# A change to a kernel

A Trainium2 kernel in raw Bass. Each change is traced through the code before it is run; then its result is given, and at the end why.

## The inputs

From the reference program:

~~~python
D_MODEL = 1024
BATCH = 1
SEQ = 512
DEPTH = 1
CHUNK = 64
MIX_WIDTH = D_MODEL
ATTN_WIDTH = MIX_WIDTH // 2
ATTN_HEAD_DIM = 64
ATTN_HEADS = ATTN_WIDTH // ATTN_HEAD_DIM
ATTN_KV_HEADS = max(1, ATTN_HEADS // 4)
ATTN_GROUP = ATTN_HEADS // ATTN_KV_HEADS
WINDOW = 128
WIN_CHUNKS = WINDOW // CHUNK
DN_WIDTH = MIX_WIDTH - ATTN_WIDTH
DN_HEAD_DIM = 128
DN_HEADS = DN_WIDTH // DN_HEAD_DIM
DN_CONV_WIDTH = 4
N_EXPERTS = 32
TOP_K = 4
D_FF = D_MODEL
SWIGLU_LIMIT = 7.0
SWIGLU_ALPHA = 1.702
MOE_BLOCK = 128
NORM_EPS = 1e-6
IN_SIZES = (ATTN_HEADS * ATTN_HEAD_DIM, ATTN_KV_HEADS * ATTN_HEAD_DIM, ATTN_KV_HEADS * ATTN_HEAD_DIM,
            DN_WIDTH, DN_WIDTH, DN_WIDTH, DN_WIDTH, DN_HEADS, DN_HEADS)
IN_WIDTH = sum(IN_SIZES)
IN_SPLITS = tuple(int(s) for s in np.cumsum(IN_SIZES)[:-1])
kernel_name = "hybrid_swa_sink_gdn_moe_block"
_drawn_inputs = setup_inputs
def setup_inputs(seed: int = 0) -> dict:
    key = jax.random.key(seed)
    ks = jax.random.split(key, 18)
    f32 = jnp.float32
    L = DEPTH
    nrm = lambda k, s: jax.random.normal(k, s, f32)
    x = nrm(ks[0], (BATCH, SEQ, D_MODEL))
    norm_mix_w = 1.0 + 0.02 * nrm(ks[1], (L, D_MODEL))
    w_in = nrm(ks[2], (L, D_MODEL, IN_WIDTH)) * D_MODEL ** -0.5
    attn_q_norm_w = 1.0 + 0.02 * nrm(ks[3], (L, ATTN_HEAD_DIM))
    attn_k_norm_w = 1.0 + 0.02 * nrm(ks[4], (L, ATTN_HEAD_DIM))
    attn_sinks = 0.5 * nrm(ks[5], (L, ATTN_HEADS))
    dn_conv_w = nrm(ks[6], (L, DN_CONV_WIDTH, 3 * DN_WIDTH)) * DN_CONV_WIDTH ** -0.5
    dn_a_log = jnp.log(jax.random.uniform(ks[7], (L, DN_HEADS), f32, 1.0, 16.0))
    dt = jnp.exp(jax.random.uniform(ks[8], (L, DN_HEADS), f32, math.log(1e-3), math.log(1e-1)))
    dn_dt_bias = dt + jnp.log(-jnp.expm1(-dt))
    dn_out_norm_w = 1.0 + 0.02 * nrm(ks[9], (L, DN_HEAD_DIM))
    w_out = nrm(ks[10], (L, MIX_WIDTH, D_MODEL)) * MIX_WIDTH ** -0.5
    norm_ffn_w = 1.0 + 0.02 * nrm(ks[11], (L, D_MODEL))
    router_w = nrm(ks[12], (L, D_MODEL, N_EXPERTS)) * D_MODEL ** -0.5
    router_b = 0.01 * nrm(ks[13], (L, N_EXPERTS))
    expert_w_gate_up = nrm(ks[14], (L, N_EXPERTS, D_MODEL, 2 * D_FF)) * D_MODEL ** -0.5
    expert_b_gate_up = 0.01 * nrm(ks[15], (L, N_EXPERTS, 2 * D_FF))
    expert_w_down = nrm(ks[16], (L, N_EXPERTS, D_FF, D_MODEL)) * D_FF ** -0.5
    expert_b_down = 0.01 * nrm(ks[17], (L, N_EXPERTS, D_MODEL))
    return {"x": x, "norm_mix_w": norm_mix_w, "w_in": w_in, "attn_q_norm_w": attn_q_norm_w,
            "attn_k_norm_w": attn_k_norm_w, "attn_sinks": attn_sinks, "dn_conv_w": dn_conv_w,
            "dn_a_log": dn_a_log, "dn_dt_bias": dn_dt_bias, "dn_out_norm_w": dn_out_norm_w,
            "w_out": w_out, "norm_ffn_w": norm_ffn_w, "router_w": router_w, "router_b": router_b,
            "expert_w_gate_up": expert_w_gate_up, "expert_b_gate_up": expert_b_gate_up,
            "expert_w_down": expert_w_down, "expert_b_down": expert_b_down}
def setup_inputs(seed=0):
    import zlib
    import numpy as np
    out = dict(_drawn_inputs(seed))
    spreads = {}
    factors = {'attn_q_norm_w': 5.147,
     'attn_k_norm_w': 6.252,
     'attn_sinks': 8.0,
     'expert_b_gate_up': 8.0,
     'expert_b_down': 8.0,
     'dn_out_norm_w': 2.697,
     'router_b': 3.101}
    for name, (base, spread) in spreads.items():
        noise = np.random.default_rng([zlib.crc32(name.encode()), seed]).standard_normal(out[name].shape)
        drawn = base * np.exp(spread * noise) if base else spread * noise
        out[name] = __import__('jax').numpy.asarray(drawn.astype(out[name].dtype))
    for name, factor in factors.items():
        out[name] = (out[name] * factor).astype(out[name].dtype)
    return out
~~~

## The kernel

This version passes the check below. Parts that the changes do not touch are left out, as marked.

~~~python
from contextlib import ExitStack
import numpy as np
import concourse.bass as bass
from concourse import mybir
from concourse.alu_op_type import AluOpType as ALU
ACT = mybir.ActivationFunctionType
AX = mybir.AxisListType
F32 = mybir.dt.float32
I32 = mybir.dt.int32
U32 = mybir.dt.uint32
P = 128
D = 1024
S = 512
NT = S // P
KD = D // P
HA, DH, KV = 8, 64, 2
HP = HA // KV
CH = 64
NCH = S // CH
HD = 4
NE, TOPK = 32, 4
EPS = 1e-6
BT = 32
MAXB = S * TOPK // BT + NE
QW = 256
ROWS = S * 4
PAD_ROW = ROWS
NC = QW // 32
LIMIT, ALPHA = 7.0, 1.702
SLABS = [(0, 256), (256, 256), (512, 256), (2304, 260), (2564, 260)] + [(768 + 256 * i, 256) for i in range(6)]
SLABW = 260
NSL = 3
TOKU = 5 * NT
CHU = 12
LEVELS = [2, 4, 8, 16, 32, 64]
def hybrid_block(nc, x, norm_mix_w, w_in, qn_w, kn_w, sinks, conv_w, a_log, dt_bias, out_norm_w, w_out,
                 norm_ffn_w, router_w, router_b, w_gu, b_gu, w_dn, b_dn, out):
    ctx = ExitStack()
    with ctx:
        def sb(name, cols, dt=F32):
            return ctx.enter_context(nc.sbuf_tensor(name, [P, cols], dt))
        sems = {}
        def S_(name):
            if name not in sems:
                sems[name] = ctx.enter_context(nc.semaphore(name))
            return sems[name]
        acc_d = out.rearrange("t (j n) -> (t j) n", j=4)
        hn_d = nc.dram_tensor("hn_scratch", (ROWS, QW), F32).ap()
        WE = [sb("W0", 24576), sb("W1", 24576)]
        W0, W1 = WE
        GUW = [w[:, 0:16384].rearrange("p (k n) -> p k n", k=KD) for w in WE]
        DNW = [w[:, 16384:24576].rearrange("p (k n) -> p k n", k=KD) for w in WE]
        ident = sb("ident", P)
        XG = sb("XG", QW)
        XT = sb("XT", 2 * P)
        GU = sb("GU", 2 * QW)
        SIG = sb("SIG", QW)
        AT = sb("AT", 2 * P)
        Y = sb("Y", QW)
        BGU = [sb("BGU0", 2 * QW), sb("BGU1", 2 * QW)]
        BDN = [sb("BDN0", QW), sb("BDN1", QW)]
        IDX = sb("IDX", MAXB + 1, U32)
        IDXC = sb("IDXC", 2, U32)
        IDXS = sb("IDXS", 1, U32)
        LASTB = sb("LASTB", NE + 1, I32)
        GATE = sb("GATE", 4 * TOPK)
        SM = sb("SM", 416)
        def small(at, n):
            return SM[:, at:at + n]
        SSX, RSX = small(0, 4), small(4, 4)
        SSA, RNA = small(8, 40), small(48, 40)
        MXS, MNEG, ESK, DEN, RDEN = [small(88 + 4 * i, 4) for i in range(5)]
        SKT = small(108, 4)
        KWT = small(112, 64)
        AL, DTB = small(176, 4), small(180, 4)
        GV, SPT, SPM = small(184, 16), small(200, 16), small(216, 16)
        BETA = small(232, 16)
        GC, GLC = small(248, 16), small(264, 16)
        NGC = small(200, 16)
        EG, EGD, EGL = small(280, 16), small(296, 16), small(312, 16)
        SSQ, RSQ = small(328, 32), small(360, 32)
        SSO, RSO = small(392, 16), small(392, 16)
        SSH, RSH = small(408, 4), small(412, 4)
        FWT = small(112, KD)
        X = W0[:, 0:4096].rearrange("p (t n) -> p t n", t=NT)
        CV = [W0[:, 512 * i:512 * i + 512] for i in range(2)]
        SG = [W0[:, 1024 + 512 * i:1536 + 512 * i] for i in range(2)]
        ST = [W0[:, 2048 + 512 * i:2560 + 512 * i] for i in range(2)]
        SGZ = [W0[:, 3072:3584], W0[:, 3584:4096]]
        UT = W0[:, 4096:8192].rearrange("p (k n) -> p k n", k=KD)
        SL = [W0[:, 8192 + i * KD * SLABW:8192 + (i + 1) * KD * SLABW].rearrange("p (k n) -> p k n", k=KD) for i in range(NSL)]
        AQ = W0[:, 14432:17504].rearrange("p (t n) -> p t n", t=NT)
        QNT = W0[:, 17504:19552].rearrange("p (c h q) -> p c h q", c=NCH, h=HP)
        KNT = W0[:, 19552:20064]
        AVS = W0[:, 20064:20448].rearrange("p (i n) -> p i n", i=3)
        MSK = [W0[:, 20480 + P * i:20608 + P * i] for i in range(7)]
        TRIU = W0[:, 21376:21504]
        ONES = W0[:, 21504:21632]
        NEGM = W0[:, 21632:21760]
        STATE = W0[:, 21760:22272]
        WO1 = W0[:, 16384:20480].rearrange("p (k n) -> p k n", k=4)
        QTM, KTM, VTM = [W1[:, 2048 * i:2048 * i + 2048].rearrange("p (t h n) -> p t h n", t=NT, h=HD)
                         for i in range(3)]
        OB = W1[:, 4096:6144].rearrange("p (t n) -> p t n", t=NT)
        WO0 = W1[:, 0:4096].rearrange("p (k n) -> p k n", k=4)
        DZ = W1[:, 6144:8224].rearrange("p (t n) -> p t n", t=NT)
        CAT = W1[:, 20480:24576].rearrange("p (k n) -> p k n", k=KD)
        def slot(i, c):
            if c >= 2:
                at = 512 * (2 * i + c - 2)
                return W0[:, at:at + 512]
            n = 2 * i + c
            return W1[:, 8224 + 512 * n:8736 + 512 * n] if n < 23 else W0[:, 22272 + 512 * (n - 23):22784 + 512 * (n - 23)]
        names = ["KH", "KB", "QN", "QE", "KBEG", "KTE", "VB", "KHT", "KBT", "QET", "QNT", "DEC", "LT"]
        B = [{n: slot(i, c) for i, n in enumerate(names)} for c in range(NT)]
        for b in B:
            b.update(INT=b["KH"], CT=b["KB"], P1=b["QN"], USOL=b["QE"], U=b["KHT"], T=b["KBT"], WT=b["QNT"], VN=b["DEC"])
        STATES = [STATE, B[0]["T"]]
        QNB = [W1[:, 8224 + 640 * i:8864 + 640 * i] for i in range(2)]
        PB = [W1[:, 9504 + 512 * i:10016 + 512 * i] for i in range(2)]
        PT = W1[:, 10528:11040]
        SQA = W1[:, 11040:11680]
        NW = W1[:, 11680:12704]
        CWR = W1[0:48, 12704:12832]
        CW = W0[:, 23808:23856]
        ZNW = W0[:, 23856:23984]
        SQD = SGZ
        HNT = [W1[:, 4096 + D * i:4096 + D * i + D].rearrange("p (k n) -> p k n", k=KD) for i in range(2)]
        HN = [W1[:, 6144 + D * i:6144 + D * i + D] for i in range(2)]
        H = [W1[:, at:at + D] for at in (9216, 10240, 11264, 8192)]
        FW = W0[:, 22272:23296]
        RW = W0[:, 23296:23552].rearrange("p (k n) -> p k n", k=KD)
        RB = W0[:, 23552:23584]
        LG = W0[:, 23584:23712].rearrange("p (t n) -> p t n", t=NT)
        MX8 = W0[:, 23712:23744].rearrange("p (t n) -> p t n", t=NT)
        MI8 = W0[:, 23744:23776].bitcast(U32).rearrange("p (t n) -> p t n", t=NT)
        MIF = W0[:, 23776:23808].rearrange("p (t n) -> p t n", t=NT)
        RT = W0[:, 20480:22272]
        OH = RT[:, 0:512].rearrange("p (t k e) -> p t k e", t=NT, k=TOPK)
        MASK = RT[:, 512:640].rearrange("p (t e) -> p t e", t=NT)
        IO32 = RT[:, 640:672]
        IOB = RT[:, 800:800 + MAXB + 1]
        ONE32 = RT[:, 900:932]
        STRU = RT[:, 932:1060]
        ONER = RT[:, 1060:1188]
        TOKM = RT[:, 1188:1192]
        PJ, PM4 = RT[:, 1192:1193], RT[:, 1193:1194]
        PJI, PMI = RT[:, 1194:1195].bitcast(I32), RT[:, 1195:1196].bitcast(I32)
        LPAD = RT[:, 1428:1428 + MAXB + 1]
        RK, TPOS, BLK = [RT[:, 1196 + 16 * i:1212 + 16 * i] for i in range(3)]
        RKI = RT[:, 1276:1292].bitcast(I32)
        NBF, BEF, BSF = [RT[:, 1292 + 32 * i:1324 + 32 * i] for i in range(3)]
        NBI = RT[:, 1388:1420].bitcast(I32)
        GSUM, GREC = RT[:, 1420:1424], RT[:, 1424:1428]
        MSUM = RT[:, 1556:1620].rearrange("p (t e) -> p t e", t=2)
        BASE = RT[:, 1620:1748].rearrange("p (t e) -> p t e", t=NT)
        LISTS = W1[:, 20480:24576]
        OHB = LISTS[:, 0:512].rearrange("p (t k e) -> p t k e", t=NT, k=TOPK)
        B1 = LISTS[:, 0:NT * TOPK * (MAXB + 1)].rearrange("p (t k b) -> p t k b", t=NT, k=TOPK)
        EQ, T1, TG = [LISTS[:, 1552 + 512 * i:2064 + 512 * i].rearrange("p (t k m) -> p t k m", t=NT, k=TOPK) for i in range(3)]
        L4, G4 = [LISTS[0:MAXB + 1, 3088 + P * i:3216 + P * i] for i in range(2)]
        GATEB = ident[:, 0:MAXB + 1]
        XGV = XG[:, :].rearrange("p (f c) -> p c f", c=NC)
        XTV = XT[:, :].rearrange("p (c f) -> p c f", c=NC)
        ACTV = GU[:, 0:QW].rearrange("p (f c) -> p c f", c=NC)
        ATV = AT[:, :].rearrange("p (c f) -> p c f", c=NC)
        PS = [ctx.enter_context(nc.psum_tensor(f"PS{i}", [P, 512], F32))[:, :] for i in range(4)]
        PSC = ctx.enter_context(nc.psum_tensor("PSC", [P, 2, 512], F32))
        PS += [PSC[:, 0, :], PSC[:, 1, :]]
        PS += [ctx.enter_context(nc.psum_tensor(f"PS{i}", [P, 512], F32))[:, :] for i in (6, 7)]
        PA = PS[0:2]
        TA, TB, AO, XP = PS[2], PS[3], PS[6], PS[7]
        RANKS = PS[6][:, 0:NT * NE].rearrange("p (t e) -> p t e", t=NT)
        COUNT = PS[7][:, 0:NE]
        LISTP, GATEP = PS[3][:, 0:MAXB + 1], PS[2][:, 0:MAXB + 1]
        LGP = [PS[5][:, 0:NE], PS[4][:, 0:NE]]
        GPS, DPS, RPS = PS[0], PS[1][:, 0:QW], PS[6][:, 0:P]
        def bc(v, n):
            a = v.shape[1]
            return v.rearrange("p (a o) -> p a o", o=1).to_broadcast([P, a, n])
        def bm(v, a):
            return v.rearrange("p (o n) -> p o n", o=1).to_broadcast([v.shape[0], a, v.shape[1]])
        def h4(v):
            return v.rearrange("p (h n) -> p h n", h=HD)
        def even(v, lv):
            return v.rearrange("p (h b two s) -> p h b two s", h=HD, two=2, s=LEVELS[lv])[:, :, :, 0, :]
        def compact(v, lv):
            return v[:, 0:HD * P // 2].rearrange("p (h b s) -> p h b s", h=HD, s=LEVELS[lv])
        def within(i, most, why):
            return i if isinstance(i, int) else nc.s_assert_within(i, 0, most, skip_runtime_bounds_check_because=why)
        block = ctx.enter_context(nc.Block())
        def rep(v, n=P):
            return v.partition_broadcast(n)
        NORM_AT = {6: (0,), 7: (1,), 8: (2,), 9: (3, 4), 10: (5, 6, 7)}
        EARLY = 11
        @block.sync
        def _(sp):
            def biases(e, p):
                sp.dma_start(BGU[p][0:P:32, :].rearrange("p (g n) -> p g n", g=2),
                             b_gu[e].rearrange("(g j n) -> j g n", g=2, j=4)).then_inc(S_(f"bias_in{p}"), 16)
                sp.dma_start(BDN[p][0:P:32, :], b_dn[e].rearrange("(j n) -> j n", j=4)).then_inc(S_(f"bias_in{p}"), 16)
            def gu_part(e, p, parts, through=None):
                for q in parts:
                    if through is not None:
                        sp.wait_ge(S_(f"gu_read{q}" if q < 3 else "gu_ps"), through)
                    sp.dma_start(GUW[p][:, 2 * q:2 * q + 2, :],
                                 w_gu[e].rearrange("(p k) n -> p k n", p=P)[:, 2 * q:2 * q + 2, :]).then_inc(S_(f"gu_in{p}{q}"), 16)
            def dn_part(e, p, parts, through=None):
                for q in parts:
                    if through is not None:
                        sp.wait_ge(S_("dn_read"), through) if q == 0 else sp.wait_ge(S_("d_ps"), through + 1)
                    sp.dma_start(DNW[p][:, 4 * q:4 * q + 4, :],
                                 w_dn[e].rearrange("(p k) n -> p k n", p=P)[:, 4 * q:4 * q + 4, :]).then_inc(S_(f"dn_in{p}{q}"), 16)
            def small_parameters():
                sp.dma_start(KWT, rep(kn_w)).then_inc(S_("par_in"), 16)
                sp.dma_start(SIG[:, 0:64], rep(qn_w)).then_inc(S_("par_in"), 16)
                for half in range(2):
                    sp.dma_start(SKT[64 * half:64 * half + 64, :],
                                sinks.rearrange("(g two) -> two g", two=2)[half].partition_broadcast(64),
                                allow_slow_non_contiguous=True).then_inc(S_("par_in"), 16)
                sp.dma_start(AL, rep(a_log)).then_inc(S_("par_in"), 16)
                sp.dma_start(DTB, rep(dt_bias)).then_inc(S_("par_in"), 16)
                sp.dma_start(ZNW, rep(out_norm_w)).then_inc(S_("par_in"), 16)
                sp.dma_start(CWR, conv_w.rearrange("j (t c) -> (j t) c", c=P)).then_inc(S_("par_in"), 16)
            for t in range(NT):
                sp.dma_start(X[:, t, :], x[t * P:(t + 1) * P, :]).then_inc(S_(f"x_in{t}"), 16)
                if t == 0:
                    sp.dma_start(NW, rep(norm_mix_w)).then_inc(S_("nw_in"), 16)
            for n, (c0, w) in enumerate(SLABS):
                if n == NSL:
                    small_parameters()
                if n >= NSL:
                    sp.wait_ge(S_("slab_used"), n - NSL + 1)
                sp.dma_start(SL[n % NSL][:, :, 0:w],
                             w_in.rearrange("(k p) n -> p k n", p=P)[:, :, c0:c0 + w]).then_inc(S_(f"slab_in{n % NSL}"), 16)
                if n == 3:
                    sp.wait_ge(S_("tok_evac"), 3 * NT)
                    for i in range(3):
                        sp.dma_start(AVS[0:64, i, :], AQ[64:P, i, 640:768]).then_inc(S_("avs_in"), 16)
                        sp.dma_start(AVS[64:P, i, :], AQ[0:64, i + 1, 640:768]).then_inc(S_("avs_in"), 16)
            sp.wait_ge(S_("att_out"), NCH)
            wo_v = w_out[512:1024, :].rearrange("(k p) n -> p k n", p=P)
            sp.dma_start(WO1, wo_v).then_inc(S_("wo_in"), 16)
            sp.wait_ge(S_("qn_ready"), NT)
            sp.wait_ge(S_("vb_ready"), NT)
            for kv in range(KV):
                sp.dma_start(WO0[kv * 64:kv * 64 + 64, :, :],
                             w_out[kv * 256:kv * 256 + 256, :].rearrange("(h d) n -> d h n", h=HP)).then_inc(S_("wo_in"), 16)
            sp.wait_ge(S_("kv_ps"), 2)
            sp.wait_ge(S_("o_ps"), 2)
            for t in range(NT - 1):
                sp.dma_start(H[t], x[t * P:(t + 1) * P, :]).then_inc(S_("res_in"), 16)
            sp.wait_ge(S_("dn_out"), 2)
            sp.dma_start(FW, rep(norm_ffn_w)).then_inc(S_("res_in"), 16)
            sp.dma_start(RW, router_w.rearrange("(k p) n -> p k n", p=P)).then_inc(S_("res_in"), 16)
            sp.dma_start(RB, rep(router_b)).then_inc(S_("res_in"), 16)
            sp.dma_start(FWT, norm_ffn_w.rearrange("(k p) -> p k", p=P), allow_slow_non_contiguous=True).then_inc(S_("res_in"), 16)
            sp.wait_ge(S_("dn_out"), NT)
            sp.dma_start(H[NT - 1], x[(NT - 1) * P:, :]).then_inc(S_("res_in"), 16)
            for q in range(4):
                sp.dma_start(GUW[0][:, 2 * q:2 * q + 2, :],
                             w_gu[0].rearrange("(p k) n -> p k n", p=P)[:, 2 * q:2 * q + 2, :]).then_inc(S_(f"gu_in0{q}"), 16)
            def residual_out(t):
                sp.wait_ge(S_("h_add"), 2 * t + 2)
                sp.dma_start(out[t * P:(t + 1) * P, :], H[t]).then_inc(S_("h_out"), 16)
            def normed_out(t):
                sp.wait_ge(S_("hn_ready"), t + 1)
                sp.dma_start(hn_d[t * 512:(t + 1) * 512, :].rearrange("(p j) n -> p (j n)", j=4), HN[t % 2]).then_inc(S_(f"hn_out{t % 2}"), 16)
            gu_part(1, 1, [3])
            dn_part(1, 1, [0])
            sp.wait_ge(S_("bias_zeros"), 4)
            biases(0, 0)
            for t in range(NT - 1):
                residual_out(t)
                normed_out(t)
            sp.wait_ge(S_("outproj"), 2 * NT)
            dn_part(0, 0, [0])
            gu_part(1, 1, [0])
            residual_out(NT - 1)
            normed_out(NT - 1)
            sp.wait_ge(S_("h_out"), 16 * NT)
            sp.wait_ge(S_("ht_ps"), 2 * NT)
            gu_part(1, 1, [2])
            sp.wait_ge(S_("hn_out0"), 16 * NT // 2)
            sp.wait_ge(S_("hn_out1"), 16 * NT // 2)
            sp.wait_ge(S_("lg_ps"), NT)
            gu_part(1, 1, [1])
            sp.wait_ge(S_("lists_done"), 2)
            sp.wait_ge(S_("gathered"), 16)
            dn_part(0, 0, [1])
            biases(1, 1)
            dn_part(1, 1, [1])
            def reload(e, p):
                through = sp.value_load(LASTB[0:1, bass.ds(e - 2, 1)], min_val=0, max_val=MAXB - 1) + 1
                gu_part(e, p, range(4), through)
                dn_part(e, p, range(2), through)
                sp.wait_ge(S_("y_free"), e - 1)
                biases(e, p)
            with sp.Fori(1, NE // 2) as r:
                reload(2 * r, 0)
                reload(2 * r + 1, 1)
            nb = sp.value_load(LASTB[0:1, NE - 1:NE], min_val=NE - 1, max_val=MAXB - 1) + 1
            sp.wait_ge(S_("scattered"), nb * 16)
            sp.sem_inc(S_("sp_passed"), 1)
        @block.gpsimd
        def _(g):
            g.memset(XG[:, :], 0.0).then_inc(S_("xg_zeroed"), 1)
            g.memset(ident[:, :], 0.0).then_inc(S_("p_a"), 1)
            g.memset(ONES, 1.0).then_inc(S_("ones"), 1)
            for b in BGU + BDN:
                g.memset(b[:, :], 0.0).then_inc(S_("bias_zeros"), 1)
            g.memset(TRIU, 1.0).then_inc(S_("p_a"), 1)
            g.memset(NEGM, 0.0).then_inc(S_("p_a"), 1)
            g.wait_ge(S_("p_a"), 3)
            g.affine_select(out=ident[:, :], in_=ident[:, :], compare_op=ALU.not_equal, fill=1.0, base=0,
                            pattern=[[-1, P]], channel_multiplier=1).then_inc(S_("ident"), 1)
            g.affine_select(out=TRIU, in_=TRIU, compare_op=ALU.is_ge, fill=0.0, base=0,
                            pattern=[[1, P]], channel_multiplier=-1).then_inc(S_("tri"), 1)
            g.affine_select(out=NEGM, in_=NEGM, compare_op=ALU.is_ge, fill=-1e30, base=0,
                            pattern=[[1, P]], channel_multiplier=-1).then_inc(S_("tri"), 1)
            for i, s in enumerate([1] + LEVELS):
                g.memset(MSK[i], 0.0).then_inc(S_("p_b"), 1)
                g.wait_ge(S_("p_b"), 4 * i + 1)
                odd = MSK[i].rearrange("p (b two s) -> p b two s", two=2, s=s)[:, :, 1, :]
                g.memset(odd, 1.0).then_inc(S_("p_b"), 1)
                g.wait_ge(S_("p_b"), 4 * i + 2)
                g.affine_select(out=odd, in_=odd, compare_op=ALU.is_ge, fill=0.0, base=0,
                                pattern=[[-2 * s, P // (2 * s)], [0, s]], channel_multiplier=1).then_inc(S_("p_b"), 1)
                g.wait_ge(S_("p_b"), 4 * i + 3)
                g.affine_select(out=odd, in_=odd, compare_op=ALU.is_ge, fill=0.0, base=s - 1,
                                pattern=[[2 * s, P // (2 * s)], [0, s]], channel_multiplier=-1).then_inc(S_("p_b"), 1)
            g.wait_ge(S_("att_out"), NCH)
            g.wait_ge(S_("dn_act"), 7)
            g.wait_ge(S_("dn_vec"), 5)
            for c in range(NT):
                b = B[c]
                hs = slice(4 * c, 4 * c + 4)
                if c == 2:
                    g.wait_ge(S_("tm_evac"), CHU)
                g.wait_ge(S_("kh_ready"), c + 1)
                g.tensor_tensor(h4(b["KTE"]), h4(b["KH"]), bc(EGD[:, hs], P), ALU.mult).then_inc(S_("p_c"), 1)
                g.wait_ge(S_("qn_ready"), c + 1)
                g.tensor_tensor(h4(b["QE"]), h4(b["QN"]), bc(EG[:, hs], P), ALU.mult).then_inc(S_("qe_ready"), 1)
                g.wait_ge(S_("kb_ready"), c + 1)
                g.tensor_tensor(h4(b["KBEG"]), h4(b["KB"]), bc(EG[:, hs], P), ALU.mult).then_inc(S_("scaled_pool"), 1)
            def below_diagonal(c, lv):
                g.tensor_tensor(h4(B[c]["CT"]), h4(B[c]["LT"]), bm(MSK[lv + 1], HD), ALU.mult).then_inc(S_("ct"), 1)
            for c in range(NT):
                g.wait_ge(S_("u_init"), c + 1)
                below_diagonal(c, 0)
            for m in range(3 * NT):
                g.wait_ge(S_("p1_ps"), m + 1)
                below_diagonal(m % NT, m // NT + 1)
                if m < NT:
                    g.tensor_tensor(h4(B[m]["VB"]), VTM[:, m, :, :], bc(BETA[:, 4 * m:4 * m + 4], P), ALU.mult).then_inc(S_("vb_ready"), 1)
            g.wait_ge(S_("dn_out"), NT)
            g.iota(PJI, pattern=[[0, 1]], base=0, channel_multiplier=1).then_inc(S_("consts"), 1)
            g.iota(TOKM, pattern=[[512, 4]], base=-ROWS, channel_multiplier=4, allow_small_or_imprecise_dtypes=True).then_inc(S_("consts"), 1)
            g.iota(IO32, pattern=[[1, 32]], base=0, channel_multiplier=0, allow_small_or_imprecise_dtypes=True).then_inc(S_("consts"), 1)
            g.iota(IOB, pattern=[[1, MAXB + 1]], base=0, channel_multiplier=0, allow_small_or_imprecise_dtypes=True).then_inc(S_("consts"), 1)
            g.memset(ONE32, 1.0).then_inc(S_("consts"), 1)
            g.memset(ONER, 1.0).then_inc(S_("consts"), 1)
            g.memset(STRU, 1.0).then_inc(S_("consts"), 1)
            g.wait_ge(S_("consts"), 7)
            g.affine_select(out=STRU, in_=STRU, compare_op=ALU.is_gt, fill=0.0, base=0,
                            pattern=[[1, P]], channel_multiplier=-1).then_inc(S_("consts"), 1)
            g.wait_ge(S_("mask"), 2)
            g.tensor_tensor(MSUM[:, 0, :], MASK[:, 0, :], MASK[:, 1, :], ALU.add).then_inc(S_("msum"), 1)
            g.wait_ge(S_("mask"), 3)
            g.wait_ge(S_("msum"), 1)
            g.tensor_tensor(MSUM[:, 1, :], MSUM[:, 0, :], MASK[:, 2, :], ALU.add).then_inc(S_("msum"), 1)
            g.wait_ge(S_("lists_done"), 1)
            g.wait_ge(S_("hn_out0"), 16 * NT // 2)
            g.wait_ge(S_("hn_out1"), 16 * NT // 2)
            ahead = g.value_load(LASTB[0:1, NE:NE + 1], min_val=NE - 3, max_val=MAXB - 3)
            def gather(i):
                at = within(i, MAXB, "no routing gives more than MAXB blocks, and one is gathered behind them")
                g.tensor_copy(IDXC[:, 0:1], IDX[:, bass.ds(at, 1)]).then_inc(S_("idx_cur"), 1)
                g.wait_ge(S_("idx_cur"), i + 1)
                g.sem_inc(S_("pool_passed"), 1)
                g.indirect_dma_start(out=XG[:, :], out_offset=None, in_=hn_d,
                                     in_offset=bass.IndirectOffsetOnAxis(ap=IDXC[:, 0:1], axis=0),
                                     bounds_check=ROWS - 1, oob_is_err=False).then_inc(S_("gathered"), 16)
            def next_gather(i):
                g.wait_ge(S_("xt_ready"), i)
                g.wait_ge(S_("gathered"), i * 16)
                gather(i)
            def scatter(i):
                at = within(i, MAXB, "no routing gives more than MAXB blocks")
                if not (isinstance(i, int) and i == 0):
                    g.wait_ge(S_("scattered"), i * 16)
                g.tensor_copy(IDXS[:, :], IDX[:, bass.ds(at, 1)]).then_inc(S_("idx_scat"), 1)
                g.wait_ge(S_("idx_scat"), i + 1)
                g.wait_ge(S_("ys_ready"), i + 1)
                g.sem_inc(S_("pool_passed"), 1)
                g.indirect_dma_start(out=acc_d, out_offset=bass.IndirectOffsetOnAxis(ap=IDXS[:, :], axis=0),
                                     in_=Y[:, :], in_offset=None, compute_op=ALU.add,
                                     bounds_check=ROWS - 1, oob_is_err=False).then_inc(S_("scattered"), 16)
# ... lines 399 to 401 left out
            next_gather(2)
            g.wait_ge(S_("h_out"), 16 * NT)
            next_gather(3)
            scatter(0)
# ... lines 406 to 411 left out
        def _(a):
            def ut_copies(t):
                for half in range(2):
                    n = 2 * t + half
                    a.wait_ge(S_("ut_ps"), n + 1)
                    a.activation(UT[:, 4 * half:4 * half + 4, t * P:(t + 1) * P], h4(PS[2 + half]), ACT.Copy).then_inc(S_("ut_ready"), 1)
            def tok_unit(n):
                s, t = n // NT, n % NT
                w = SLABS[s][1]
                dst = AQ[:, t, 256 * s:256 * s + 256] if s < 3 else DZ[:, t, 260 * (s - 3):260 * (s - 3) + 260]
                a.wait_ge(S_("proj_ps"), n + 1)
                a.activation(dst, PA[n % 2][:, 0:w], ACT.Copy).then_inc(S_("tok_evac"), 1)
# ... lines 424 to 452 left out
            def qk_copies(t):
                a.wait_ge(S_("qk_ps"), t + 1)
                a.activation(QNT[:, 2 * t:2 * t + 2, :, :].rearrange("p c h q -> p h c q"),
                             TA.rearrange("p (h c q) -> p h c q", h=4, c=2), ACT.Copy)
                a.activation(KNT[:, t * P:(t + 1) * P], TB[:, 0:P], ACT.Copy).then_inc(S_("kt_ready"), 1)
            qk_copies(0)
            qk_copies(1)
            def square(n):
                a.wait_ge(S_("tm_evac"), 4 * (n // NT + 1))
                a.wait_ge(S_("z_done"), NT)
                if n >= 2:
                    a.wait_ge(S_("ssq"), n - 1)
                a.activation(h4(SQD[n % 2]), [QTM, KTM][n // NT][:, n % NT, :, :], ACT.Square).then_inc(S_("sq_done"), 1)
            def prepare(c):
                b = B[c]
                a.wait_ge(S_("kh_ready"), c + 1)
                for h in range(HD):
                    hs = slice(h * P, (h + 1) * P)
                    ins = a.activation(b["KB"][:, hs], b["KH"][:, hs], ACT.Copy, scale=BETA[:, 4 * c + h:4 * c + h + 1])
                ins.then_inc(S_("kb_ready"), 1)
                a.wait_ge(S_("dsub"), c + 1)
                for h in range(HD):
                    hs = slice(h * P, (h + 1) * P)
                    ins = a.activation(b["DEC"][:, hs], b["DEC"][:, hs], ACT.Exp, bias=NGC[:, 4 * c + h:4 * c + h + 1])
                ins.then_inc(S_("decay"), 1)
                for i, n in enumerate(("KHT", "KBT", "QNT", "QET")):
                    a.wait_ge(S_("dt_ps"), 4 * c + i + 1)
                    a.activation(b[n], PS[4 + i % 2], ACT.Copy).then_inc(S_("dt_ready"), 1)
            for i in range(CHU + 2):
                if i in (1, 2):
                    qk_copies(i + 1)
                if i == 2:
                    a.wait_ge(S_("dn_vec"), 5)
                    a.activation(EG, GC, ACT.Exp).then_inc(S_("dn_act"), 1)
                    a.activation(EGD, EGD, ACT.Exp).then_inc(S_("dn_act"), 1)
                    a.activation(EGL, GLC, ACT.Exp).then_inc(S_("dn_act"), 1)
                if i == CHU - 1:
                    a.wait_ge(S_("meansq"), NT + 2)
                    a.activation(RSQ, SSQ, ACT.Sqrt).then_inc(S_("sqrt"), 1)
                if i < CHU:
                    a.wait_ge(S_("conv"), 4 * i + 4)
                    if i >= 2:
                        a.wait_ge(S_("silu"), i - 1)
                    a.activation(SG[i % 2], CV[i % 2], ACT.Sigmoid).then_inc(S_("sig"), 1)
                if i < NCH:
                    a.wait_ge(S_("shifted"), i + 1)
                    w = P if i else CH
                    pv = PB[i % 2].rearrange("p (g n) -> p g n", g=4)[:, :, 0:w]
                    a.activation(pv, pv, ACT.Exp).then_inc(S_("exps_done"), 1)
                    a.activation(ESK, MNEG, ACT.Exp).then_inc(S_("exps_done"), 1)
                if 1 <= i <= NCH:
                    n = i - 1
                    k = P if n else CH
                    a.wait_ge(S_("pt_ps"), n + 1)
                    if n:
                        a.wait_ge(S_("pv_ps"), n)
                    a.activation(PT[0:k, :], TA[0:k, :], ACT.Copy).then_inc(S_("pt_ready"), 1)
                if 2 <= i:
                    u = i - 2
                    sub, hd = u // 4, u % 4
                    a.wait_ge(S_("st_ps"), u + 1)
                    dst = [QTM, KTM, VTM][sub][:, :, hd, :]
                    a.activation(dst, h4(XP), ACT.Copy).then_inc(S_("tm_evac"), 1)
                if 2 <= i < NCH + 2:
                    n = i - 2
                    a.wait_ge(S_("pv_ps"), n + 1)
                    a.activation(CAT[:, 0:4, n * CH:(n + 1) * CH], AO[:, 0:256].rearrange("p (h q) -> p h q", h=4), ACT.Copy).then_inc(S_("att_out"), 1)
                for n in NORM_AT.get(i, ()):
                    square(n)
                if i > EARLY:
                    prepare(i - EARLY - 1)
            for c in range(2, NT):
                prepare(c)
            def t0_copy(c):
                a.wait_ge(S_("t0_ps"), c + 1)
                a.activation(B[c]["T"], PS[c % 2], ACT.Copy).then_inc(S_("t_ready"), 1)
            t0_copy(0)
            t0_copy(1)
            for m in range(len(LEVELS) * NT):
                lv, bank, p1 = m // NT, PS[4 + m % 2], B[m % NT]["P1"]
                a.wait_ge(S_("p1_ps"), m + 1)
                if lv < 4:
                    a.activation(p1[:, 0:HD * 64], bank[:, 0:HD * 64], ACT.Copy).then_inc(S_("p1_ready"), 1)
                elif lv == 4:
                    a.activation(p1[:, 0:HD * 32], bank[:, 0:HD * 32], ACT.Copy).then_inc(S_("p1_ready"), 1)
                else:
                    a.activation(p1[64:P, 0:HD * 64], bank[64:P, 0:HD * 64], ACT.Copy).then_inc(S_("p1_ready"), 1)
                if m < 2:
                    t0_copy(m + 2)
            def uw_copies(c):
                a.wait_ge(S_("uw_ps"), 2 * c + 1)
                a.activation(B[c]["USOL"], PS[2], ACT.Copy).then_inc(S_("uw"), 1)
                a.wait_ge(S_("uw_ps"), 2 * c + 2)
                a.activation(B[c]["WT"], PS[3], ACT.Copy).then_inc(S_("uw"), 1)
            def dcat_copy(c):
                a.wait_ge(S_("dcat_ps"), c + 1)
                a.activation(CAT[:, 4:8, c * P:(c + 1) * P], h4(PS[2 + c % 2]), ACT.Copy).then_inc(S_("dcat"), 1)
            uw_copies(0)
            uw_copies(1)
            for i in range(NT + 1):
                if i < NT:
                    a.wait_ge(S_("o_ps"), i + 1)
                    a.activation(OB[:, i, :], PS[6 - 2 * (i % 2)], ACT.Copy).then_inc(S_("o_evac"), 1)
                    a.wait_ge(S_("o_evac"), i + 1)
                    if i + 2 < NT:
                        uw_copies(i + 2)
                    a.activation(B[i]["LT"], OB[:, i, :], ACT.Square).then_inc(S_("sq_done"), 1)
                else:
                    dcat_copy(0)
                if i:
                    cs = slice(4 * (i - 1), 4 * i)
                    a.wait_ge(S_("meansq"), NT + 2 + i)
                    a.activation(RSO[:, cs], SSO[:, cs], ACT.Sqrt).then_inc(S_("sqrt"), 1)
            for c in range(1, NT):
                dcat_copy(c)
            for t in range(NT):
                a.wait_ge(S_("h_add"), 2 * t + 2)
                if t >= 2:
                    a.wait_ge(S_(f"hn_out{t % 2}"), 16)
                a.activation(HN[t % 2], H[t], ACT.Square, accum_out=SSH[:, t:t + 1]).then_inc(S_("ssh"), 1)
                a.wait_ge(S_("meansq"), 2 * NT + 3 + t)
                a.activation(RSH[:, t:t + 1], SSH[:, t:t + 1], ACT.Sqrt).then_inc(S_("sqrt"), 1)
                for half in range(2):
                    a.wait_ge(S_("ht_ps"), 2 * t + half + 1)
                    if t >= 2:
                        a.wait_ge(S_("lg_ps"), t - 1)
                    a.activation(HNT[t % 2][:, 4 * half:4 * half + 4, :], h4(PS[2 + half]), ACT.Copy).then_inc(S_("ht_ready"), 1)
            a.wait_ge(S_("v_gate"), NT)
            a.activation(GATE[:, :], GATE[:, :], ACT.Exp).then_inc(S_("gexp"), 1)
            a.wait_ge(S_("lists_done"), 1)
            last = a.value_load(LASTB[0:1, NE - 1:NE], min_val=NE - 1, max_val=MAXB - 1)
            nb = last + 1
            def sigmoid(i):
                a.wait_ge(S_("gate_ready"), i + 1)
                if not (isinstance(i, int) and i == 0):
                    a.wait_ge(S_("act_ready"), i)
                if not isinstance(i, int):
                    a.wait_ge(S_("ys_ready"), i - 1)
                a.activation(SIG[:, :], GU[:, 0:QW], ACT.Sigmoid, scale=ALPHA).then_inc(S_("sig_ready"), 1)
            def y_scale(i):
                at = within(i, MAXB, "no routing gives more than MAXB blocks")
                a.wait_ge(S_("y_ready"), i + 2)
                if not (isinstance(i, int) and i == 0):
                    a.wait_ge(S_("scattered"), i * 16)
                a.activation(Y[:, :], SIG[:, :], ACT.Copy, scale=GATEB[:, bass.ds(at, 1)]).then_inc(S_("ys_ready"), 1)
            sigmoid(0)
            sigmoid(1)
            y_scale(0)
            with a.Fori(2, nb) as i:
                sigmoid(i)
                y_scale(i - 1)
            y_scale(last)
        @block.tensor
        def _(pe):
            def mm(o, l, r, st, sp_):
                return pe.matmul(o, l, r, start=st, stop=sp_)
            pe.wait_ge(S_("ident"), 1)
            def u_transposes(t):
                pe.wait_ge(S_("u_ready"), t + 1)
                for half in range(2):
                    n = 2 * t + half
                    if n >= 2:
                        pe.wait_ge(S_("ut_ready"), n - 1)
                    for j in range(4):
                        k = 4 * half + j
                        last = pe.transpose(PS[2 + half][:, j * P:(j + 1) * P], X[:, t, k * P:(k + 1) * P], ident[:, :])
                    last.then_inc(S_("ut_ps"), 1)
            def bank_free(n):
                m = n - 2
                if m < 0:
                    return
                if m < TOKU:
                    pe.wait_ge(S_("tok_evac"), m + 1)
                else:
                    pe.wait_ge(S_("conv"), 4 * (m - TOKU) + 4)
            def tok_unit(n):
                s, t = n // NT, n % NT
                w = SLABS[s][1]
                if t == 0:
                    pe.wait_ge(S_(f"slab_in{s % NSL}"), 16 * (s // NSL + 1))
                if s == 0:
                    pe.wait_ge(S_("ut_ready"), 2 * t + 2)
                bank_free(n)
                for k in range(KD):
                    last = mm(PA[n % 2][:, 0:w], UT[:, k, t * P:(t + 1) * P], SL[s % NSL][:, k, 0:w], k == 0, k == KD - 1)
                last.then_inc(S_("proj_ps"), 1)
                if t == NT - 1:
                    pe.transpose(TB[:, 0:P], ident[:, :], ident[:, :]).then_inc(S_("slab_used"), 1)
            u_transposes(0)
            for n in range(TOKU):
                if n < NT - 1:
                    u_transposes(n + 1)
                tok_unit(n)
            def conv_unit(i):
                n, s = TOKU + i, 5 + i // 2
                if i % 2 == 0:
                    pe.wait_ge(S_(f"slab_in{s % NSL}"), 16 * (s // NSL + 1))
                bank_free(n)
                for k in range(KD):
                    last = mm(PA[n % 2], SL[s % NSL][:, k, (i % 2) * P:(i % 2) * P + P], UT[:, k, :], k == 0, k == KD - 1)
                last.then_inc(S_("proj_ps"), 1)
            pe.wait_ge(S_("par_in"), 16 * 8)
            pe.transpose(XP[:, 0:48], CWR, ident[0:48, 0:48]).then_inc(S_("cw_ps"), 1)
            conv_unit(0)
            def qk_transposes(t):
                pe.wait_ge(S_("qkn"), 3 * t + 3)
                if t:
                    pe.wait_ge(S_("kt_ready"), t)
                q = QNB[t % 2]
                for h in range(4):
                    pe.transpose(TA[:, h * P:(h + 1) * P], q[:, h * P:(h + 1) * P], ident[:, :])
                pe.transpose(TB[:, 0:P], q[:, 512:640], ident[:, :]).then_inc(S_("qk_ps"), 1)
            qk_transposes(0)
            qk_transposes(1)
            pe.wait_ge(S_("kt_ready"), 2)
            pe.wait_ge(S_("avs_in"), 16 * 6)
            def headwise(bank, sem, l, r):
                for h in range(HD):
                    hs = slice(h * P, (h + 1) * P)
                    last = mm(bank[:, hs], l[:, hs], r[:, hs], True, True)
                last.then_inc(S_(sem), 1)
            def dt(c, i, n, ready, count):
                m = 4 * c + i
                pe.wait_ge(S_(ready), count)
                if m >= 2:
                    pe.wait_ge(S_("dt_ready"), m - 1)
                for h in range(HD):
                    last = pe.transpose(PS[4 + m % 2][:, h * P:(h + 1) * P], B[c][n][:, h * P:(h + 1) * P], ident[:, :])
                last.then_inc(S_("dt_ps"), 1)
            def li(c):
                pe.wait_ge(S_("dt_ready"), 4 * c + 3)
                if c:
                    pe.wait_ge(S_("li"), 2 * c)
                headwise(PS[2], "li_ps", B[c]["KHT"], B[c]["KBT"])
                headwise(PS[3], "li_ps", B[c]["KHT"], B[c]["QNT"])
            def prepare(c):
                if c:
                    pe.wait_ge(S_("dsub"), c)
                for h in range(HD):
                    last = mm(AO[:, h * P:(h + 1) * P], GV[:, 4 * c + h:4 * c + h + 1].to_broadcast([P, P]), TRIU, True, True)
                last.then_inc(S_("grow_ps"), 1)
                dt(c, 0, "KH", "kh_ready", c + 1)
                dt(c, 1, "KB", "kb_ready", c + 1)
                dt(c, 2, "QN", "qn_ready", c + 1)
                if c:
                    li(c - 1)
                dt(c, 3, "QE", "qe_ready", c + 1)
# ... lines 700 to 766 left out
            def t0(c):
                pe.wait_ge(S_("u_init"), c + 1)
                if c >= 2:
                    pe.wait_ge(S_("t_ready"), c - 1)
                for h in range(HD):
                    hs = slice(h * P, (h + 1) * P)
                    last = pe.transpose(PS[c % 2][:, hs], B[c]["U"][:, hs], ident[:, :])
                last.then_inc(S_("t0_ps"), 1)
# ... lines 775 to 778 left out
            STEPS = len(LEVELS) * NT
            def corners(lv):
                return [(b, b + 32, 32) for b in (0, 64)] if lv == 4 else [(0, 64, 64)]
# ... lines 782 to 829 left out
            def uw(c):
                pe.wait_ge(S_("u_upd"), (len(LEVELS) - 1) * NT + c + 1)
                pe.wait_ge(S_("uw") if c else S_("li"), 2 * c if c else 2 * NT)
                pe.wait_ge(S_("vb_ready"), c + 1)
                headwise(PS[2], "uw_ps", B[c]["U"], B[c]["VB"])
                headwise(PS[3], "uw_ps", B[c]["KBEG"], B[c]["U"])
            def dcat(c):
                pe.wait_ge(S_("dn_out"), c + 1)
                if c >= 2:
                    pe.wait_ge(S_("dcat"), c - 1)
                for h in range(HD):
                    last = pe.transpose(PS[2 + c % 2][:, h * P:(h + 1) * P], OB[:, c, h * P:(h + 1) * P], ident[:, :])
                last.then_inc(S_("dcat_ps"), 1)
            early = [(half, k) for half in range(2) for k in range(4)]
            def early_outproj(count):
                for _ in range(count):
                    half, k = early.pop(0)
                    mm(PS[half], CAT[:, k, 0:P], WO0[:, k, half * 512:half * 512 + 512], k == 0, False)
# ... lines 848 to 875 left out
            def h_transposes(t):
                pe.wait_ge(S_("h_add"), 2 * t + 2)
                pe.wait_ge(S_("dcat"), NT)
                for half in range(2):
                    if t:
                        pe.wait_ge(S_("ht_ready"), 2 * t - 1 + half)
                    for j in range(4):
                        k = 4 * half + j
                        last = pe.transpose(PS[2 + half][:, j * P:(j + 1) * P], H[t][:, k * P:(k + 1) * P], ident[:, :])
                    last.then_inc(S_("ht_ps"), 1)
            def logits(t):
                pe.wait_ge(S_("ht_ready"), 2 * t + 2)
                if t >= 2:
                    pe.wait_ge(S_("logits"), t - 1)
                for k in range(KD):
                    last = mm(LGP[t % 2], HNT[t % 2][:, k, :], RW[:, k, :], k == 0, k == KD - 1)
                last.then_inc(S_("lg_ps"), 1)
            for n in range(2 * NT):
# ... lines 894 to 896 left out
                if n >= 2:
                    pe.wait_ge(S_("h_add"), n - 1)
                for k in range(0 if t else 4, KD):
                    w = WO0[:, k, :] if k < 4 else WO1[:, k - 4, :]
# ... lines 901 to 971 left out
            def more_blocks(e, p, before, rnd):
                last = pe.value_load(LASTB[0:1, bass.ds(e, 1)], min_val=0, max_val=MAXB - 1)
                with pe.If(last > before + 1):
                    with pe.Fori(before + 2, last + 1) as i:
                        gate_up(i, p, rnd, False, False)
                        down(i - 1, p, rnd)
                return last
            def expert(e, p, before, rnd, prnd):
                gate_up(before + 1, p, rnd, True, False)
                down(before, 1 - p, prnd)
                return more_blocks(e, p, before, rnd)
# ... lines 983 to 999 left out
        def _(v):
            stt, tt, ts = v.scalar_tensor_tensor, v.tensor_tensor, v.tensor_scalar
            chain = [0]
            def link(ins):
                chain[0] += 1
                ins.then_inc(S_("v_chain"), 1)
                v.wait_ge(S_("v_chain"), chain[0])
# ... lines 1007 to 1023 left out
            def qk_normed(t):
                if t >= 2:
                    v.wait_ge(S_("qk_ps"), t - 1)
                q = QNB[t % 2]
                tt(q[:, 0:512].rearrange("p (h g d) -> p g h d", h=4, g=2),
                   AQ[:, t, 0:512].rearrange("p (g h d) -> p g h d", g=2, h=4),
                   RNA[:, 10 * t:10 * t + 8].rearrange("p (g h o) -> p g h o", g=2, o=1).to_broadcast([P, 2, 4, 64]), ALU.mult).then_inc(S_("qkn"), 1)
                k = q[:, 512:640].rearrange("p (g d) -> p g d", g=2)
                tt(k, AQ[:, t, 512:640].rearrange("p (g d) -> p g d", g=2), bc(RNA[:, 10 * t + 8:10 * t + 10], 64), ALU.mult).then_inc(S_("qkn"), 1)
                v.wait_ge(S_("qkn"), 3 * t + 2)
                tt(k, k, bm(KWT, 2), ALU.mult).then_inc(S_("qkn"), 1)
# ... lines 1035 to 1072 left out
            def silu(i):
                v.wait_ge(S_("sig"), i + 1)
                if i >= 2:
                    v.wait_ge(S_("st_ps"), i - 1)
                tt(ST[i % 2], CV[i % 2], SG[i % 2], ALU.mult).then_inc(S_("silu"), 1)
# ... lines 1078 to 1090 left out
            def softmax_b(n):
                w = P if n else CH
                pb = PB[n % 2].rearrange("p (g n) -> p g n", g=4)[:, :, 0:w]
                v.wait_ge(S_("exps_done"), 2 * n + 1)
                if n:
                    v.wait_ge(S_("pnorm"), n)
                link(v.tensor_reduce(DEN, pb, AX.X, ALU.add))
                v.wait_ge(S_("exps_done"), 2 * (n + 1))
                link(tt(DEN, DEN, ESK, ALU.add))
                link(v.reciprocal(RDEN, DEN))
                tt(pb, pb, bc(RDEN, w), ALU.mult).then_inc(S_("pnorm"), 1)
            def scaled(c):
                b = B[c]
                tt(h4(b["KH"]), KTM[:, c, :, :], bc(RSQ[:, 8 * c + 4:8 * c + 8], P), ALU.mult).then_inc(S_("kh_ready"), 1)
                tt(h4(b["QN"]), QTM[:, c, :, :], bc(RSQ[:, 8 * c:8 * c + 4], P), ALU.mult).then_inc(S_("qn_ready"), 1)
                v.wait_ge(S_("grow_ps"), c + 1)
                tt(h4(b["DEC"]), h4(AO), bm(NEGM, HD), ALU.add).then_inc(S_("dsub"), 1)
            def decayed(c):
                b = B[c]
                v.wait_ge(S_("decay"), c + 1)
                v.wait_ge(S_("li_ps"), 2 * c + 1)
                tt(b["LT"], PS[2], b["DEC"], ALU.mult).then_inc(S_("li"), 1)
                v.wait_ge(S_("li_ps"), 2 * c + 2)
                v.wait_ge(S_("scaled_pool"), c + 1)
                tt(b["INT"], PS[3], b["DEC"], ALU.mult).then_inc(S_("li"), 1)
                v.wait_ge(S_("li"), 2 * c + 1)
                link(tt(h4(b["CT"]), h4(b["LT"]), bm(MSK[0], HD), ALU.mult))
                tt(h4(b["U"]), bm(ident[:, :], HD), h4(b["CT"]), ALU.subtract).then_inc(S_("u_init"), 1)
# ... lines 1119 to 1214 left out
            def top4(t):
                v.wait_ge(S_("lg_ps"), t + 1)
                stt(out=LG[:, t, :], in0=LGP[t % 2], scalar=RSH[:, t:t + 1], in1=RB, op0=ALU.mult, op1=ALU.add).then_inc(S_("logits"), 1)
                v.wait_ge(S_("logits"), t + 1)
                link(v.max(MX8[:, t, :], LG[:, t, :]))
                link(v.max_index(MI8[:, t, :], MX8[:, t, :], LG[:, t, :]))
                link(v.tensor_copy(MIF[:, t, :], MI8[:, t, :]))
                ts(GATE[:, 4 * t:4 * t + 4], MX8[:, t, 0:4], MX8[:, t, 0:1], None, ALU.subtract).then_inc(S_("v_gate"), 1)
                v.wait_ge(S_("consts"), 8)
                link(tt(OH[:, t], bm(IO32, TOPK), bc(MIF[:, t, 0:TOPK], NE), ALU.is_equal))
                v.tensor_reduce(MASK[:, t, :], OH[:, t].rearrange("p k e -> p e k"), AX.X, ALU.add).then_inc(S_("mask"), 1)
            def normed(t):
                stt(out=HN[t % 2], in0=H[t], scalar=RSH[:, t:t + 1], in1=FW, op0=ALU.mult, op1=ALU.mult).then_inc(S_("hn_ready"), 1)
            for t in range(NT):
                for half in range(2):
                    v.wait_ge(S_("outproj"), 2 * t + half + 1)
                    hh = H[t][:, half * 512:half * 512 + 512]
                    tt(hh, hh, PS[half], ALU.add).then_inc(S_("h_add"), 1)
                    if half == 0 and t >= 2:
                        top4(t - 2)
                    if half == 0 and t == 3:
# ... lines 1236 to 1239 left out
                        link(ts(PJ, PJ, float(PAD_ROW), None, ALU.add))
                v.wait_ge(S_("h_add"), 2 * t + 2)
                v.wait_ge(S_("ssh"), t + 1)
                ts(SSH[:, t:t + 1], SSH[:, t:t + 1], 1.0 / D, EPS, ALU.mult, ALU.add).then_inc(S_("meansq"), 1)
# ... lines 1244 to 1264 left out
            def blocks_of(t):
                tt(B1[:, t], bm(IOB, TOPK), bc(BLK[:, 4 * t:4 * t + 4], MAXB + 1), ALU.is_equal).then_inc(S_("b1_ready"), 1)
# ... lines 1267 to 1285 left out
            def x_turn(i):
                v.wait_ge(S_("gathered"), (i + 1) * 16)
                v.transpose(XTV, XGV).then_inc(S_("xt_ready"), 1)
# ... lines 1289 to 1308 left out
            def spread_biases(e, p, rnd):
                v.wait_ge(S_(f"bias_in{p}"), rnd)
                v.sem_inc(S_("bias_passed"), 1)
                v.stream_shuffle(BGU[p][:, :], BGU[p][:, :], [0] * 32).then_inc(S_("bias_spread"), 1)
                v.stream_shuffle(BDN[p][:, :], BDN[p][:, :], [0] * 32).then_inc(S_("bias_spread"), 1)
                v.wait_ge(S_("bias_spread"), 2 * (e + 1))
            def y_evac(i, p):
                v.wait_ge(S_("d_ps"), i + 2)
                tt(SIG[:, :], DPS, BDN[p][:, :], ALU.add).then_inc(S_("y_ready"), 1)
# ... lines 1318 to 1328 left out
            def expert(e, p, before, brnd):
                spread_biases(e, p, brnd)
                activate(before + 1, p, False)
                y_evac(before, 1 - p)
                v.memset(IDXC[:, 1:2], 0).then_inc(S_("y_free"), 1)
                last = v.value_load(LASTB[0:1, bass.ds(e, 1)], min_val=0, max_val=MAXB - 1)
                with v.If(last > before + 1):
                    with v.Fori(before + 2, last + 1) as i:
                        activate(i, p, False)
                        y_evac(i - 1, p)
                return last
# ... lines 1340 to 1347 left out
_INS = ["x", "norm_mix_w", "w_in", "attn_q_norm_w", "attn_k_norm_w", "attn_sinks", "dn_conv_w", "dn_a_log", "dn_dt_bias",
        "dn_out_norm_w", "w_out", "norm_ffn_w", "router_w", "router_b", "expert_w_gate_up", "expert_b_gate_up",
        "expert_w_down", "expert_b_down"]
def kernel(**inputs):
# ... lines 1352 to 1357 left out
    for name in _INS:
        a = _np.ascontiguousarray(inputs[name])[0]
        arrays[f"in_{name}"] = a
        args.append(nc.dram_tensor(f"in_{name}", a.shape, _mybir.dt.from_np(a.dtype), kind="ExternalInput").ap())
    out = nc.dram_tensor("out_0", (S, D), _mybir.dt.float32, kind="ExternalOutput").ap()
# ... lines 1363 to 1366 left out
~~~

## The check

Each version is built for the chip and then run in the instruction-level simulator with its race detector on. The run must end, and the outputs must be finite and agree with the reference within bounds. A version can fail by a data race, a semaphore race, a deadlock, NaN or inf, wrong values, a read of memory that it has not written, or a refusal by the build. The simulator fills memory that was never written with NaN and refuses most reads of bytes that still belong to an earlier tile.

## Change 1, to the kernel above

~~~diff
--- before.py
+++ after.py
@@ -260,24 +260,13 @@
             for q in range(4):
                 sp.dma_start(GUW[0][:, 2 * q:2 * q + 2, :],
                              w_gu[0].rearrange("(p k) n -> p k n", p=P)[:, 2 * q:2 * q + 2, :]).then_inc(S_(f"gu_in0{q}"), 16)
-            def residual_out(t):
-                sp.wait_ge(S_("h_add"), 2 * t + 2)
-                sp.dma_start(out[t * P:(t + 1) * P, :], H[t]).then_inc(S_("h_out"), 16)
-            def normed_out(t):
-                sp.wait_ge(S_("hn_ready"), t + 1)
-                sp.dma_start(hn_d[t * 512:(t + 1) * 512, :].rearrange("(p j) n -> p (j n)", j=4), HN[t % 2]).then_inc(S_(f"hn_out{t % 2}"), 16)
             gu_part(1, 1, [3])
             dn_part(1, 1, [0])
             sp.wait_ge(S_("bias_zeros"), 4)
             biases(0, 0)
-            for t in range(NT - 1):
-                residual_out(t)
-                normed_out(t)
             sp.wait_ge(S_("outproj"), 2 * NT)
             dn_part(0, 0, [0])
             gu_part(1, 1, [0])
-            residual_out(NT - 1)
-            normed_out(NT - 1)
             sp.wait_ge(S_("h_out"), 16 * NT)
             sp.wait_ge(S_("ht_ps"), 2 * NT)
             gu_part(1, 1, [2])
@@ -577,6 +566,9 @@
                     if t >= 2:
                         a.wait_ge(S_("lg_ps"), t - 1)
                     a.activation(HNT[t % 2][:, 4 * half:4 * half + 4, :], h4(PS[2 + half]), ACT.Copy).then_inc(S_("ht_ready"), 1)
+                a.dma_start(out[t * P:(t + 1) * P, :], H[t]).then_inc(S_("h_out"), 16)
+                a.wait_ge(S_("hn_ready"), t + 1)
+                a.dma_start(hn_d[t * 512:(t + 1) * 512, :].rearrange("(p j) n -> p (j n)", j=4), HN[t % 2]).then_inc(S_(f"hn_out{t % 2}"), 16)
             a.wait_ge(S_("v_gate"), NT)
             a.activation(GATE[:, :], GATE[:, :], ACT.Exp).then_inc(S_("gexp"), 1)
             a.wait_ge(S_("lists_done"), 1)
~~~

### Trace

1. The diff by hunk.
 - Hunk 1 (sync queue): removes `residual_out` and `normed_out` and their calls, with the waits on `h_add` and `hn_ready`. Touches `H[t]`, `HN[t % 2]`, `out`, `hn_d`, `h_out`, `hn_out0/1`.
 - Hunk 2 (scalar queue): at the end of each `t` trip, adds a DMA of `H[t]` to `out`, a wait on `hn_ready` for `t + 1`, and a DMA of `HN[t % 2]` to `hn_d`, with the same increments.

2. Legality and sources of the new DMAs. The Trainium skill's DMA page names SP and ACT as issuers of plain HWDGE copies, and both copies are plain, without cast. `H[t]` is [128, 1024] in SBUF, and `out[t * P:(t + 1) * P, :]` has the same shape. `HN[t % 2]` is [128, 1024], and 512 rows of 256 regrouped by `j=4` also give [128, 1024]. `H[t]` gets its sum from the vector engine: `tt(hh, hh, PS[half], ALU.add).then_inc(S_("h_add"), 1)`. The scalar loop begins with `a.wait_ge(S_("h_add"), 2 * t + 2)`: 2 for t=0, 6 for t=2, 8 for t=3. The DMA therefore reads finished sums. `HN` is finished by `normed(t)`, which increments `hn_ready`, and the new wait stands between. Both sources are written before they are read.

3. Reuse of `HN`. At t=2 the scalar engine waits `hn_out0` >= 16 before `a.activation(HN[t % 2], H[t], ACT.Square, ...)`. That 16 comes from the t=0 DMA, issued two trips earlier on the same queue. At t=3 `hn_out1` >= 16 comes from t=1. The second DMA on each semaphore is issued only after the first was waited for, so no two increments in flight can meet one wait. `h_out` takes four DMAs, but its readers wait only for 64, the full sum. The semaphore counts stay unambiguous.

4. Can the scalar engine now stall on `hn_ready`? At trip t it has already done Square (`ssh`), Sqrt (`sqrt`) and both `HNT` copies (`ht_ready`). The vector loop's printed part for trip t needs `outproj`, then `top4(t - 2)`, which needs `lg_ps` t-1 and so `ht_ready` 2t-2, from scalar trip t-2. After that it needs `ssh` t+1, already given. For t=0: `outproj` 1 and 2, `ssh` 1, then `meansq`. For t=3: `lg_ps` 2, then `ssh` 4. The place of the `normed(t)` call falls in lines 1244 to 1264, left out, so its exact position is not guessed. No printed vector line before it needs a scalar trip beyond t. The tensor queue's `h_transposes(t)` waits `h_add`, `dcat` and `ht_ready`, none of which lies behind the new wait of the same trip. No cycle appears in the printed lines.

5. Early loads on the sync queue. `gu_part(1, 1, [3])` fills W1 columns 12288 to 16383 and `dn_part(1, 1, [0])` fills 16384 to 20479; both were issued before the removed calls in either version. `biases(0, 0)` is also unchanged. Then `sp.wait_ge(S_("outproj"), 2 * NT)` waits for 8, and `dn_part(0, 0, [0])` fills W0 16384 to 20479, which is `WO1`. `gu_part(1, 1, [0])` fills W1 0 to 4095, which is `WO0`. Both were read by the output projection, whose last increment is the eighth `outproj`. Those two loads remain held.

6. The load that reuses `H`. `gu_part(1, 1, [2])` writes `GUW[1][:, 4:6, :]`, W1 columns 8192 to 12287. `H` stands at 9216, 10240, 11264 and, for t=3, 8192, each 1024 wide. All four buffers are overwritten. The remaining waits are `h_out` >= 64 and `ht_ps` >= 8. The readers of `H[3]` are:
 - the output DMA, covered by `h_out`;
 - `h_transposes(3)`, covered by `ht_ps` 8;
 - the scalar Square of t=3, which the vector engine answers through `ssh` and `meansq` before the scalar queue issues the output DMA;
 - `normed(3)`, `stt(out=HN[t % 2], in0=H[t], ..., in1=FW, ...)`, on the vector engine.
 The question is what holds the load until `normed(3)` has read columns 8192 to 9215.

7. Testing that last reader. In the old code the sync queue passed `sp.wait_ge(S_("hn_ready"), NT)` inside `normed_out(NT - 1)` before this load. That wait has gone from the sync queue. The scalar queue's replacement comes after the DMA that feeds `h_out`:
 `a.dma_start(out[...], H[t]).then_inc(S_("h_out"), 16)`
 `a.wait_ge(S_("hn_ready"), t + 1)`
 For t=2 this still helps: `hn_ready` >= 3 is passed before the t=3 trip, so `H[0]` to `H[2]` are released before the fourth `h_out`. For t=3 the wait for 4 comes after the fourth output DMA is issued, and nothing on the scalar queue after it feeds `h_out`. `h_out` 64 therefore does not imply `hn_ready` 4.

8. Other paths that could order it. `ht_ps` 8 comes from `h_transposes(3)`, printed in full: it waits `h_add` 8, `dcat` 4 and `ht_ready` 5 and 6. None implies `normed(3)`. `outproj` 8 precedes `h_add` 8, and so precedes `normed(3)` as well. The scalar Sqrt for t=3 is waited on by the vector side ahead of the scaling, so it points the wrong way. The `hn_out0` and `hn_out1` waits, which do imply `hn_ready` 4, stand on the sync queue after the q=2 load. A DMA's own latency is no ordering, and the Trainium skill's overview states that engines run in parallel and synchronise only through semaphores.

9. The remaining loads. `gu_part(1, 1, [1])` covers W1 4096 to 8191, which is `HNT` and `HN`; it still follows `hn_out0` and `hn_out1` at 32 each and `lg_ps` 4. The pool queue's gathers wait for both `hn_out` counts and its scatter for `h_out` 64, so the DRAM accesses stay ordered.

10. Weighing. The deadlock question closes on the printed lines, apart from the unseen place of `normed`. One fault remains: the vector read of `H[3]` in `normed(3)` and the sync queue's weight load into W1 8192 to 9215 have nothing between them. Values may come out right on the simulated timing, but the race detector looks at order. The forecast is a data race on that buffer.

Verdict before the run: it fails with a data race (chance of passing: 7 in 100).

### Result

The version failed with a data race.

~~~text
RaceCondition: Single-core race (core 0)
WRITE(W1) without proper synchronization with prior op READ(W1) which is DVE instruction #340, but this WRITE is only synchronized with DVE instructions through #338. The current op is SDMA packets on HWDGE queue of SP (qSPDynamicHW) engines 0,1,2,3,4,5,6,7,8,9,10,11,12,13,14,15 (#51 on engine 0).
Prior Instruction I-4117 : DVE TensorScalarPtr wait:S[v_chain]>=106 out=[dt.float32@W1_set+7168:[[24576, 128], [1, 1024]]] in=[dt.float32@W1_set+8192:[[24576, 128], [1, 1024]], dt.float32@SM_set+415:[[416, 128], [1, 1]], dt.float32@W0_set+22272:[[24576, 128], [1, 1024]]] op0=AluOpType.mult reverse0=False op1=AluOpType.mult reverse1=False apply_transpose=False is_tensor_scalar_addr=False is_scalar_tensor_tensor=True is_tensor_tensor_scan=False negate_second_output=False  update:S[hn_ready]++1
Current Instruction I-123 :  SP DMACopy wait:S[ht_ps]>=8 out=[dt.float32@W1_set+8192:[[24576, 128], [1, 4096]]] in=[dt.float32@in_expert_w_gate_up_set+2105344:[[16384, 128], [1, 4096]]] queue=qSPDynamicHW mode=Copy oob_is_err=True cce_op=AluOpType.bypass single_packet=False ant_dge_precooked=True  update:S[gu_in12]+=16
~~~

## Trying a fix

Step 7 found this. DVE #340 is `normed(3)`, reading `H[3]` at W1+8192 and raising `hn_ready`. I-123 is `gu_part(1, 1, [2])`, synchronized only through DVE #338. Its sync queue can regain the wait for `hn_ready` at NT; both DMAs can stay on the scalar queue.

~~~diff
--- before.py
+++ after.py
@@ -270,4 +270,5 @@
             sp.wait_ge(S_("h_out"), 16 * NT)
             sp.wait_ge(S_("ht_ps"), 2 * NT)
+            sp.wait_ge(S_("hn_ready"), NT)
             gu_part(1, 1, [2])
             sp.wait_ge(S_("hn_out0"), 16 * NT // 2)
~~~

The load into W1 8192 to 12287 now follows all four `normed` reads, while `h_out` and `ht_ps` cover the other readers. `hn_ready` reaches 4 without this load, since the version before the change waited for it ahead of the same load. A second race hidden behind the first is possible, but the `q=1` load keeps its `hn_out0`, `hn_out1` and `lg_ps` waits. The left-out lines carry the remaining risk. Chance of passing: 93 in 100.

The patched version passed the check.

The run confirms that the restored wait orders the load and the check found no second fault behind the first; the patched version was not run on a chip. The patch cures the fault and leaves both stores on the scalar queue. It keeps this load behind the last scaling, as it was before the change; the `q=1` load, and so every load after it on the sync queue, already waited for stores that imply that scaling. Moving the scalar queue's wait for `hn_ready` above its store of `H[t]` would order the load too, since `h_out` 64 would then imply `hn_ready` 4; that version was not run.

## Why change 1 failed

The deciding rule is in the Trainium skill's overview: engines run in parallel and synchronise only through semaphores. Before the change, the wait inside the last `normed_out` call protected these columns, although it was written for the store. A chip is exposed to the same unordered overwrite: if the load landed first, `HN[1]` would be scaled from expert weights. How often that would happen has not been measured.

The trace in hindsight. The forecast before the run was right, and steps 6 and 7 decided it: they named the reader, the columns and the store issued ahead of its wait. Step 4 left the place of the `normed` call open because those lines are left out. The pass of the patched version, which keeps the scalar queue's new wait, shows no deadlock from it in that run.

To carry over. When stores move to another queue, list each wait that leaves the old queue and check which later instructions there it also ordered, such as an overwrite of bytes that a third engine reads, where the store's own completion does not cover that read.
